# A change to a kernel

A Trainium2 kernel in Tile for eight cores. Each change is traced through the code before it is run; then its result is given, and at the end why.

## The inputs

From the reference program:

~~~python
D_MODEL = 2048
BATCH = 1
SEQ = 512
DEPTH = 1
CHUNK = 64
N_META = 16
D_RWKV = 1024
RWKV_HEAD = 64
N_RWKV_HEADS = D_RWKV // RWKV_HEAD
D_DECAY_LORA = 64
D_AAA_LORA = 64
D_CONV = 1024
CONV_GROUP = 64
CONV_WIDTH = 3
RMS_EPS = 1e-6
LNX_EPS = 64e-5
RW_COLS = 4 * D_RWKV + D_DECAY_LORA + D_AAA_LORA
CV_COLS = 4 * D_CONV
IN_COLS = RW_COLS + CV_COLS
D_MIX = D_RWKV + D_CONV
kernel_name = "hymba_rwkv7_shortconv_block"
_drawn_inputs = setup_float32
def setup_float32(seed: int = 0) -> dict:
    key = jax.random.key(0)
    ks = jax.random.split(key, 20)
    f32 = jnp.float32
    x = jax.random.normal(ks[0], (BATCH, SEQ, D_MODEL), f32)
    meta_tokens = jax.random.normal(ks[1], (N_META, D_MODEL), f32)
    norm_in_g = 1.0 + 0.05 * jax.random.normal(ks[2], (DEPTH, D_MODEL), f32)
    w_in = jax.random.normal(ks[3], (DEPTH, D_MODEL, IN_COLS), f32) * D_MODEL ** -0.5
    mu_shift = jax.random.uniform(ks[4], (DEPTH, RW_COLS), f32)
    w0 = jax.random.uniform(ks[5], (DEPTH, D_RWKV), f32, minval=-6.0, maxval=1.0)
    w_lora_up = jax.random.normal(ks[6], (DEPTH, D_DECAY_LORA, D_RWKV), f32) * D_DECAY_LORA ** -0.5
    a0 = 0.1 * jax.random.normal(ks[7], (DEPTH, D_RWKV), f32)
    a_lora_up = jax.random.normal(ks[8], (DEPTH, D_AAA_LORA, D_RWKV), f32) * D_AAA_LORA ** -0.5
    k_k = 0.85 + 0.05 * jax.random.normal(ks[9], (DEPTH, D_RWKV), f32)
    k_a = 1.0 + 0.05 * jax.random.normal(ks[10], (DEPTH, D_RWKV), f32)
    r_k = 0.1 * jax.random.normal(ks[11], (DEPTH, N_RWKV_HEADS, RWKV_HEAD), f32)
    lnx_g = 1.0 + 0.05 * jax.random.normal(ks[12], (DEPTH, D_RWKV), f32)
    lnx_b = 0.01 * jax.random.normal(ks[13], (DEPTH, D_RWKV), f32)
    conv_w = jax.random.normal(ks[14], (DEPTH, CONV_WIDTH, D_CONV), f32) * CONV_WIDTH ** -0.5
    w_out = jax.random.normal(ks[15], (DEPTH, D_MIX, D_MODEL), f32) * D_MIX ** -0.5
    norm_f_g = 1.0 + 0.05 * jax.random.normal(ks[16], (D_MODEL,), f32)
    return {"x": x, "meta_tokens": meta_tokens, "norm_in_g": norm_in_g, "w_in": w_in,
            "mu_shift": mu_shift, "w0": w0, "w_lora_up": w_lora_up, "a0": a0,
            "a_lora_up": a_lora_up, "k_k": k_k, "k_a": k_a, "r_k": r_k,
            "lnx_g": lnx_g, "lnx_b": lnx_b, "conv_w": conv_w, "w_out": w_out,
            "norm_f_g": norm_f_g}
def setup_float32(seed=0):
    import zlib
    import numpy as np
    out = dict(_drawn_inputs(seed))
    spreads = {}
    factors = {'w_lora_up': 3.754,
     'a0': 5.063,
     'k_k': 12.272,
     'k_a': 3.761,
     'lnx_g': 3.981,
     'lnx_b': 28.445}
    for name, (base, spread) in spreads.items():
        noise = np.random.default_rng([zlib.crc32(name.encode()), seed]).standard_normal(out[name].shape)
        drawn = base * np.exp(spread * noise) if base else spread * noise
        out[name] = __import__('jax').numpy.asarray(drawn.astype(out[name].dtype))
    for name, factor in factors.items():
        out[name] = (out[name] * factor).astype(out[name].dtype)
    return out
def setup_inputs():
    return {k: jnp.asarray(v).astype(jnp.bfloat16) for k, v in setup_float32(0).items()}
~~~

## The kernel

This version passes the check below.

~~~python
import numpy as np
import ml_dtypes
from concourse import mybir
import concourse.bass as bass
from concourse.libnrt import PhysicalAddress, get_dma_mask_from_physical
SH = ("core_a", "core_b", "hbm")
GROUPS = [list(range(8))]
BF = mybir.dt.bfloat16
F32 = mybir.dt.float32
AF = mybir.ActivationFunctionType
ALU = mybir.AluOpType
L, NM, D = 528, 16, 2048
HL = 264
def input_shard_spec():
    return {
        "w0": (None, SH), "a0": (None, SH), "k_k": (None, SH), "k_a": (None, SH),
        "r_k": (None, SH, None), "lnx_g": (None, SH), "lnx_b": (None, SH),
        "conv_w": (None, None, SH), "w_lora_up": (None, None, SH), "a_lora_up": (None, None, SH),
        "w_out": (None, None, SH), "norm_f_g": (SH,),
    }
def _consts():
    c = {}
    i64 = np.zeros((128, 64)); cen = np.zeros((128, 64)); mn = np.zeros((128, 128)); mb = np.zeros((128, 64)); mi = np.zeros((128, 64))
    t = np.arange(64)
    for h in range(2):
        for s in range(64):
            p = 64 * h + s
            i64[p, s] = 1
            cen[p, :] = -1.0 / 64
            cen[p, s] += 1
            mn[p, :64] = -1.0 * (t < s); mn[p, 64:] = -1.0 * (s < t)
            mb[p] = s < t
            mi[p] = s <= t
    c["i64"] = i64; c["cen"] = cen; c["mn"] = mn; c["mb"] = mb; c["mi"] = mi
    bo = np.zeros((128, 128)); bo[:64, :64] = 1; bo[64:, 64:] = 1
    c["bones"] = bo; c["bmean"] = bo / 64
    off, cur = {}, 0
    for k, v in c.items():
        off[k] = (cur, v.shape[1]); cur += v.shape[1]
    return np.concatenate(list(c.values()), 1), off
def _select():
    s = np.zeros((8, 83, 67 + 32))
    for r in range(8):
        for c in range(67):
            if r:
                s[r, c, c] = 1
            elif c:
                s[r, c - 17 if c >= 17 else 66 + c, c] = 1
        s[r, :32, 67:] = np.eye(32)
    return s.reshape(8 * 83, 99)
def _peer(arm, r):
    node_base = arm.logical - arm.logical % 8
    for q in range(8):
        pa = PhysicalAddress.from_phys(arm.pa.host_device_id * 8 + q, node_id=arm.node_id_4)
        if pa.to_logical() == node_base + r:
            return pa
def kernel(tc, ins, outs):
    nc = tc.nc
    V, S, P, T = nc.vector, nc.scalar, nc.gpsimd, nc.tensor
    pid = nc.partition_id()
    out = outs[0]
    x, meta, w_in = ins["x"][0], ins["meta_tokens"], ins["w_in"][0]
    cst, off = _consts()
    cdram = nc.inline_tensor(cst.astype(ml_dtypes.bfloat16), name="cst_tab")
    sdram = nc.inline_tensor(_select().astype(ml_dtypes.bfloat16), name="sel_tab")
    from contextlib import ExitStack
    with ExitStack() as es:
        sb = es.enter_context(tc.sbuf_pool(name="sb", bufs=1))
        wk = es.enter_context(tc.sbuf_pool(name="wk", bufs=2))
        pp = es.enter_context(tc.psum_pool(name="pp", bufs=2))
        pr = es.enter_context(tc.psum_pool(name="pr", bufs=1))
        es.enter_context(tc.manual_schedule(engines={mybir.EngineType.PE, mybir.EngineType.Activation, mybir.EngineType.DVE}))
        def tl(name, shape, dt=BF):
            return sb.tile(shape, dt, name=name)
        def pslot(name, shape, dt=F32):
            return pp.tile(shape, dt, name=name, tag="pp")
        def pbank(name, shape, tag, dt=F32):
            return pr.tile(shape, dt, name=name, tag=tag)
        def after(late, *early):
            for e in early:
                tc.add_manual_dep(late.ins, e.ins.name, mybir.DependencyInfo(mybir.DependencyClass.NoSync, mybir.DependencyReason.DATA), reason="order")
        LNEXP, EXPTANH = "natural_log_exp_and_others", "exp_and_others"
        def table(name, prev):
            i = S.preload_act_table_set(name)
            after(i, prev)
            return i
        S.preload_act_table_set(LNEXP)
        warm = tl("warm", [128, 256])
        V.memset(warm[:], 1.0)
        pwm = pslot("pwm", [128, 2, 512])
        for i in range(30):
            T.matmul(pwm[:, i % 2, 0:256], lhsT=warm[:, 0:128], rhs=warm[:], start=True, stop=True)
        xm = tl("xm", [83, D])
        sel = tl("sel", [83, 99])
        prg = tl("prg", [16, 128])
        prow = tl("prow", [16, 128])
        ct = tl("ct", [128, cst.shape[1]])
        C = {k: ct[:, o:o + n] for k, (o, n) in off.items()}
        dma = nc.sync.dma_start
        wv = w_in.rearrange("(k p) c -> p k c", p=128)
        colbase = {"r": 0, "k": 1024, "v": 2048, "g": 3072, "Bg": 4224, "Cg": 5248, "hc": 6272, "gc": 7296}
        wt = {}
        mine = tl("mine", [128, 16, 66]); zsb = tl("zsb", [128, 66]); mz = tl("mz", [128, 16, 67])
        wlo = tl("wlo", [128, 256]); aglo = tl("aglo", [128, 8, 256])
        def loadw(j, gate=None, ks=(0, 16)):
            if j not in wt:
                wt[j] = wk.tile([128, 16, 128], BF, name=f"w_{j}", tag="w", bufs=5)
            if gate is not None:
                V.tensor_copy(wt[j][0:1, ks[0], 0:1], gate)
            dma(out=wt[j][:, ks[0]:ks[1]], in_=wv[:, ks[0]:ks[1], bass.ds(pid * 128 + colbase[j], 128)])
        sdma, gdma = S.dma_start, P.dma_start
        V.memset(prow[:], 0.0)
        before = nc.s_assert_within(pid * 66 - ((pid + 7) >> 3) * 17, 0, 445, skip_runtime_bounds_check_because="66 r - 17 for r in 1..7, 0 for r = 0")
        dma(out=xm[0:67, :], in_=x[bass.ds(before, 67), :])
        sdma(out=xm[67:83, :], in_=meta[:, :])
        sdma(out=prg[:], in_=ins["norm_in_g"][0].rearrange("(k c) -> k c", c=128))
        sdma(out=prow[4:5, :], in_=ins["mu_shift"][:, 4096:4224])
        dma(out=sel[:], in_=sdram[bass.ds(pid * 83, 83), :])
        dma(out=prow[0:4, :], in_=ins["mu_shift"][0, 0:4096].rearrange("(j c) -> j c", j=4)[:, bass.ds(pid * 128, 128)])
        sdma(out=prow[5:6, :], in_=ins["w0"][:, :])
        loadw("k")
        dma(out=wlo[:].rearrange("p (j c) -> p j c", j=2), in_=w_in[bass.ds(pid * 256, 256), 4096:4224].rearrange("(j p) c -> p j c", p=128))
        loadw("v", None, (0, 8))
        gdma(out=prow[9:10, :], in_=ins["r_k"][:].rearrange("a h n -> a (h n)"))
        gdma(out=prow[10:11, :], in_=ins["lnx_g"][:, :])
        gdma(out=prow[11:12, :], in_=ins["lnx_b"][:, :])
        gdma(out=prow[12:15, :], in_=ins["conv_w"][0])
        for j, nm in enumerate(["a0", "k_k", "k_a"]):
            gdma(out=prow[6 + j:7 + j, :], in_=ins[nm][:, :])
        lup = tl("lup", [128, 128])
        dma(out=lup[0:64, :], in_=ins["w_lora_up"][0])
        dma(out=lup[64:128, :], in_=ins["a_lora_up"][0])
        def late_loads():
            V.tensor_copy(ct[0:1, 0:1], zsb[0:1, 0:1])
            dma(out=ct[:], in_=cdram[:, :])
            loadw("r", zsb[0:1, 0:1], (0, 8))
            loadw("r", None, (8, 16))
            for j in ["gc", "g", "hc", "Cg", "Bg"]:
                loadw(j)
        def last_loads():
            V.tensor_copy(wo[0:1, 0, 0:1], sgc[0:1, 0:1])
            V.tensor_copy(gf[0:1, 0:1], sgc[0:1, 0:1])
            V.tensor_copy(xres[0:1, 0, 0:1], sgc[0:1, 0:1])
            dma(out=xres[:], in_=x.rearrange("(i p) c -> p i c", p=128)[:, :, bass.ds(pid * 256, 256)])
            dma(out=gf[:], in_=ins["norm_f_g"][:].unsqueeze(0).to_broadcast([128, 256]))
            dma(out=wo[:], in_=ins["w_out"][0].rearrange("(k p) c -> p k c", p=128))
        wo = tl("wo", [128, 16, 256])
        xres = tl("xres", [128, 4, 256])
        gf = tl("gf", [128, 256])
        agh = [tl(f"agh{j}", [128, 8, 4, 66]) for j in range(4)]
        agz = tl("agz", [128, 8, 66])
        mix, ag = {}, {}
        MK = [("c", 0), ("c", 1), ("r", 0), ("r", 1)]
        for b, hf in MK:
            mix[b, hf] = tl(f"mix{b}{hf}", [128, 256])
            ag[b, hf] = tl(f"ag{b}{hf}", [128, 8, 256])
        gb = [tl(f"gb{i}", [128, 8, 258], mybir.dt.uint16) for i in range(4)]
        gbB, gbF = [t[:].bitcast(BF) for t in gb], [t[:].bitcast(F32) for t in gb]
        cc = es.enter_context(tc.collective(replica_groups=GROUPS, sems=14,
                                            shared_outs=[aglo[:]] + [t[:] for t in agh] + [agz[:]] + [ag[k][:] for k in MK] + [t[:] for t in gb]))
        sem = dict(zip(["lo", "h0", "h1", "h2", "h3", "z"] + MK + [0, 1, 2, 3], cc.sems))
        def gather(key, dst, src):
            inc = cc.remote_dma_broadcast_einops(dst, src, remote_sem=sem[key], repeat="R p f -> S p R f")
            cc.wait_inc(sem[key], inc, acquire=[dst])
        epsb = tl("epsb", [128, 3], F32)
        V.memset(epsb[:, 0:1], 1e-6)
        V.memset(epsb[:, 1:2], 64e-5)
        V.memset(epsb[:, 2:3], 12.0 * float(np.log(2.0)))
        eps_in, eps_ln, b_kk = epsb[:, 0:1], epsb[:, 1:2], epsb[:, 2:3]
        smask = tl("smask", [128, L])
        P.memset(smask[:], 1.0)
        P.memset(smask[:, 0:1], 0.0)
        P.memset(smask[:, 16:L:64], 0.0)
        ss = tl("ss", [83, 2], F32)
        junk = tl("junk", [128, 2, 1024])
        S.activation(junk[0:83, 0], xm[:, 0:1024], AF.Square, accum_out=ss[:, 0:1])
        V.scalar_tensor_tensor(junk[0:83, 1], in0=xm[:, 1024:2048], scalar=1.0, in1=xm[:, 1024:2048], op0=ALU.mult, op1=ALU.mult, accum_out=ss[:, 1:2])
        rs = tl("rs", [83, 1], F32)
        V.tensor_scalar(rs[:], ss[:, 0:1], ss[:, 1:2], D * 1e-6, op0=ALU.add, op1=ALU.add)
        S.activation(rs[:], rs[:], AF.Ln, scale=1.0 / D)
        rs_i = S.activation(rs[:], rs[:], AF.Exp, scale=-0.5)
        dh = tl("dh", [83, 67]); dl = tl("dl", [83, 67])
        V.tensor_scalar(dh[:], sel[:, 0:67], rs[:], None, op0=ALU.mult)
        V.scalar_tensor_tensor(dl[:], in0=sel[:, 0:67], scalar=rs[:], in1=dh[:], op0=ALU.mult, op1=ALU.subtract)
        psg = pbank("psg", [128, 16], "b2", BF)
        T.transpose(psg[:], prg[:], sel[0:16, 67:83])
        gin = tl("gin", [128, 16], F32)
        V.tensor_copy(gin[:], psg[:])
        for j in range(4):
            pt = pr.tile([128, 4, 67], F32, name="xp", tag=["a1", "b1", "a2", "b2"][j])
            for kk in range(4):
                k = 4 * j + kk
                T.matmul(pt[:, kk], lhsT=xm[:, 128 * k:128 * k + 128], rhs=dh[:], start=True, stop=False)
                T.matmul(pt[:, kk], lhsT=xm[:, 128 * k:128 * k + 128], rhs=dl[:], start=False, stop=True)
            if j != 1:
                V.tensor_tensor(mine[:, 4 * j:4 * j + 4], in0=pt[:, :, 1:67], in1=gin[:, 4 * j:4 * j + 4].unsqueeze(2).to_broadcast([128, 4, 66]), op=ALU.mult)
            else:
                for kk in range(4):
                    S.activation(mine[:, 4 * j + kk], pt[:, kk, 1:67], AF.Copy, scale=gin[:, 4 * j + kk:4 * j + kk + 1])
                pre1 = table(EXPTANH, rs_i)
            gather(f"h{j}", agh[j][:].rearrange("p r k t -> p r (k t)"), mine[:, 4 * j:4 * j + 4].rearrange("p k t -> p (k t)"))
            V.tensor_tensor(mz[:, 4 * j:4 * j + 4, 0], in0=pt[:, :, 0], in1=gin[:, 4 * j:4 * j + 4], op=ALU.mult)
            if j == 1:
                gather("lo", aglo[:], wlo[:])
        for j in range(4):
            V.tensor_copy(mz[:, 4 * j:4 * j + 4, 1:67], mine[:, 4 * j:4 * j + 4])
        for i in range(4):
            V.memset(gbF[i], 0.0)
            if i == 1:
                loadw("v", mz[0:1, 15, 1:2], (8, 16))
        pwm = pslot("pwm", [128, 2, 512])
        for i in range(20):
            T.matmul(pwm[:, i % 2, 0:256], lhsT=warm[:, 0:128], rhs=warm[:], start=True, stop=True)
        h2 = lambda ap: ap.rearrange("p (a b) -> p a b", a=2)
        class Fill:
            todo, ps, k, late, pre = [], None, 0, [], False
        def steps(ps, j, ks):
            for k in ks:
                for a in range(2):
                    T.matmul(ps[:, a, 0:HL].rearrange("p (r t) -> p r t", r=4), lhsT=wt[j][:, k, :], rhs=agh[k // 4][:, 4 * a:4 * a + 4, k % 4, :],
                             start=k == 0, stop=k == 15)
        def fill(n):
            for _ in range(n):
                if not Fill.todo:
                    return
                j, done = Fill.todo[0]
                if j == "Bg":
                    last(done)
                    continue
                if Fill.ps is None:
                    Fill.ps, Fill.k = pslot("psp", [128, 2, 512]), 0
                steps(Fill.ps, j, [Fill.k])
                Fill.k += 1
                if Fill.k == 16:
                    ps, Fill.ps = Fill.ps[:, :, 0:HL], None
                    Fill.todo.pop(0)
                    done(ps)
        def last(done):
            if Fill.ps is None:
                Fill.ps, Fill.k = [pslot("psp", [128, 512]) for _ in range(2)], 0
            a, k = divmod(Fill.k, 16)
            r0, r1 = ((0, 5), (5, 8))[a]
            T.matmul(Fill.ps[a][:, 0:66 * (r1 - r0)].rearrange("p (r t) -> p r t", t=66), lhsT=wt["Bg"][:, k, :], rhs=agh[k // 4][:, r0:r1, k % 4, :],
                     start=k == 0, stop=k == 15)
            Fill.k += 1
            if k == 15:
                done(Fill.ps, a)
            if Fill.k == 32:
                Fill.todo.pop(0)
        t1 = {j: tl(f"t1_{j}", [128, L + 2]) for j in ("k", "v", "r", "g")}
        for j in t1:
            P.memset(t1[j][:, 0:1], 0.0)
        def shift0(j, src, mi):
            S.activation(h2(t1[j][:, 1:L + 1]), src, AF.Copy, scale=col(mi))
        def shift1(j, src, mi):
            V.scalar_tensor_tensor(h2(p_[j][:]), in0=src, scalar=mu1[:, mi:mi + 1], in1=h2(t1[j][:, 0:L]), op0=ALU.mult, op1=ALU.add)
        pad = {j: tl(f"pad_{j}", [128, 48 + L]) for j in ("v", "al", "be", "ka", "rho")}
        for j in ("v", "al", "be", "ka"):
            P.memset(pad[j][:, 0:48], 0.0)
        p_ = {j: tl(f"p_{j}", [128, L]) for j in ("k", "r", "g")}
        p_["v"] = pad["v"][:, 48:48 + L]
        kt, v_, r_, g_ = p_["k"], p_["v"], p_["r"], p_["g"]
        sq = tl("sq", [128, L]); rho = pad["rho"][:, 48:48 + L]; kp = tl("kp", [128, L]); rk1 = tl("rk1", [128, 512]); rr = tl("rr", [128, 512])
        tg = tl("tg", [128, 512]); sg = tl("sg", [128, 512])
        tgc = tl("tgc", [128, L]); sgc = tl("sgc", [128, L]); hc = tl("hc", [128, L]); u = tl("u", [128, L])
        marks = {}
        cc3 = [tl(f"cc{j}", [128, 512]) for j in range(3)]
        c1 = tl("c1", [128, 512]); c2 = tl("c2", [128, 512])
        def done_r(ps):
            Fill.late.append((lambda: shift0("r", ps, 0), lambda: shift1("r", ps, 0)))
            Fill.late.append((None, products))
        def products():
            V.tensor_tensor(rho[:], in0=r_[:], in1=Pb[:, 1:L + 1], op=ALU.mult)
            S.activation(rr[:], r_[:, 16:L], AF.Copy, scale=col(9))
            P.tensor_tensor(rk1[:], in0=rr[:], in1=kp[:, 16:L], op=ALU.mult)
        def done_g(ps):
            Fill.late.append((lambda: shift0("g", ps, 3), lambda: shift1("g", ps, 3)))
            Fill.late.append((None, gate0))
            Fill.late.append((None, gate))
        def gate0():
            i = S.activation(tg[:], g_[:, 16:L], AF.Tanh, scale=0.5)
            marks["pre3"] = table(LNEXP, i)
        def gate():
            V.tensor_scalar(tg[:], tg[:], 0.5, 0.5, op0=ALU.mult, op1=ALU.add)
            V.tensor_tensor(sg[:], in0=tg[:], in1=g_[:, 16:L], op=ALU.mult)
        def flush():
            preflush()
            if Fill.late:
                post = Fill.late.pop(0)[1]
                Fill.pre = False
                post()
        def preflush():
            if Fill.late and not Fill.pre:
                Fill.pre = True
                if Fill.late[0][0]:
                    Fill.late[0][0]()
        def done_gc(ps):
            def tanh():
                pre4 = table(EXPTANH, marks["exp"])
                after(S.activation(h2(tgc[:]), ps, AF.Tanh, scale=0.5), pre4)
            def gated():
                V.scalar_tensor_tensor(h2(sgc[:]), in0=h2(tgc[:]), scalar=1.0, in1=ps, op0=ALU.add, op1=ALU.mult)
                last_loads()
            Fill.late += [(None, tanh), (None, gated)]
        def done_hc(ps):
            S.activation(h2(hc[:]), ps, AF.Copy)
        def done_Cg(ps):
            V.tensor_tensor(h2(u[:]), in0=h2(hc[:]), in1=ps, op=ALU.mult)
            taps()
        def taps():
            S.activation(cc3[0][:], u[:, 14:L - 2], AF.Copy, scale=cwh[:, 0:1])
            V.tensor_scalar(cc3[1][:], u[:, 15:L - 1], cwh[:, 1:2], None, op0=ALU.mult)
            V.tensor_scalar(cc3[2][:], u[:, 16:L], cwh[:, 2:3], None, op0=ALU.mult)
            V.tensor_tensor(c1[:], in0=cc3[1][:], in1=cc3[2][:], op=ALU.add)
            V.tensor_tensor(c1[:], in0=c1[:], in1=cc3[0][:], op=ALU.add)
        def done_Bg(ps, a):
            if a == 0:
                V.tensor_tensor(c2[:], in0=c1[:], in1=sgc[:, 16:L], op=ALU.mult)
                V.tensor_tensor(mix["c", 0][:], in0=c2[:, 0:256], in1=ps[0][:, 16:272], op=ALU.mult)
            else:
                norm2(1)
                V.tensor_tensor(mix["c", 1][:, 0:58], in0=c2[:, 256:314], in1=ps[0][:, 272:330], op=ALU.mult)
                V.tensor_tensor(mix["c", 1][:, 58:256], in0=c2[:, 314:512], in1=ps[1][:, 0:198], op=ALU.mult)
            gather(("c", a), ag["c", a][:], mix["c", a][:])
        Fill.todo = [("r", done_r), ("gc", done_gc), ("g", done_g), ("hc", done_hc), ("Cg", done_Cg), ("Bg", done_Bg)]
        psk, psv = (pslot("psp", [128, 2, 512]) for _ in range(2))
        steps(psk, "k", range(0, 4))
        steps(psv, "v", range(0, 4))
        pst = pbank("pst", [128, 16], "b1", BF)
        T.transpose(pst[:], prow[:], sel[0:16, 67:83])
        prm = tl("prm", [128, 16], F32)
        V.tensor_copy(prm[:], pst[:])
        col = lambda j: prm[:, j:j + 1]
        mu1 = tl("mu1", [128, 5], F32)
        V.tensor_scalar(mu1[:], prm[:, 0:5], -1.0, 1.0, op0=ALU.mult, op1=ALU.add)
        hw = tl("hw", [128, 4], F32)
        V.tensor_scalar(hw[:], prm[:, 5:9], 0.5, None, op0=ALU.mult)
        ka1 = tl("ka1", [128, 1], F32)
        V.tensor_scalar(ka1[:], prm[:, 8:9], -0.5, 1.0, op0=ALU.mult, op1=ALU.add)
        kkh = tl("kkh", [128, 1], F32)
        V.tensor_scalar(kkh[:], prm[:, 7:8], 0.5, None, op0=ALU.mult)
        cwh = tl("cwh", [128, 3], F32)
        V.tensor_scalar(cwh[:], prm[:, 12:15], 0.5, None, op0=ALU.mult)
        bkk = tl("bkk", [128, 128]); kk2 = tl("kk2", [128, 1], F32)
        V.tensor_tensor(kk2[:], in0=prm[:, 7:8], in1=prm[:, 7:8], op=ALU.mult)
        steps(psk, "k", range(4, 8))
        pz = pbank("pz", [128, 67], "a1")
        for k in range(16):
            T.matmul(pz[:], lhsT=aglo[:, k // 2, 128 * (k % 2):128 * (k % 2) + 128], rhs=mz[:, k], start=k == 0, stop=k == 15)
        steps(psv, "v", range(4, 8))
        tz = tl("tz", [128, 66])
        S.activation(tz[:], pz[:, 0:66], AF.Copy, scale=col(4))
        V.scalar_tensor_tensor(zsb[:], in0=pz[:, 1:67], scalar=mu1[:, 4:5], in1=tz[:], op0=ALU.mult, op1=ALU.add)
        after(S.activation(zsb[0:64, :], zsb[0:64, :], AF.Tanh), pre1)
        gather("z", agz[:], zsb[:])
        late_loads()
        steps(psk, "k", range(8, 14))
        agzf = agz[:].rearrange("p r t -> p (r t)")
        th = tl("th", [128, L], F32); tha = tl("tha", [128, L])
        lw = tl("lw", [128, L], F32); cum = tl("cum", [128, L], F32)
        Pb = tl("Pb", [128, L + 2]); Pn = tl("Pn", [128, L]); PC = tl("PC", [128, 9], F32)
        V.memset(Pb[:, 0:1], 1.0)
        kPe = tl("kPe", [128, L])
        aa = tl("aa", [128, L]); fk = tl("fk", [128, L]); kaP = tl("kaP", [128, L]); fkP = tl("fkP", [128, L])
        al, be, ka = (pad[j][:, 48:48 + L] for j in ("al", "be", "ka"))
        c5 = float(0.5 * np.exp(-0.5))
        span = ((0, 272), (272, L))
        pup = {}
        def lora(hf):
            t0, t1 = span[hf]
            for w, rows in enumerate((slice(0, 64), slice(64, 128))):
                pup[hf, w] = pbank("pup", [128, t1 - t0], ("a1", "b1", "a2", "b2")[2 * hf + w])
                T.matmul(pup[hf, w][:], lhsT=lup[rows, :], rhs=agzf[rows, t0:t1], start=True, stop=True)
        def lora_tanh(hf, w):
            return S.activation((th, tha)[w][:, slice(*span[hf])], pup[hf, w][:], AF.Tanh, scale=0.5, bias=hw[:, w:w + 1])
        ri = tl("ri", [128, L]); kr = tl("kr", [128, L])
        n2s = tl("n2s", [128, L], F32)
        def knorm(hf):
            sl = slice(*span[hf])
            n2 = pbank("n2", [128, span[hf][1] - span[hf][0]], ("a1", "b1")[hf])
            T.matmul(n2[:], lhsT=bkk[:], rhs=sq[:, sl], start=True, stop=True)
            V.tensor_scalar(n2s[:, sl], n2[:], 1e-24, None, op0=ALU.max)
        def kunit(hf):
            sl = slice(*span[hf])
            after(S.activation(n2s[:, sl], n2s[:, sl], AF.Ln, scale=float(2.0 ** 24)), pre2)
            i = S.activation(ri[:, sl], n2s[:, sl], AF.Exp, scale=-0.5, bias=b_kk)
            V.tensor_tensor(kr[:, sl], in0=kt[:, sl], in1=ri[:, sl], op=ALU.mult)
            return i
        def decay(hf):
            sl = slice(*span[hf])
            V.tensor_scalar(lw[:, sl], th[:, sl], -c5, -c5, op0=ALU.mult, op1=ALU.add)
            V.tensor_tensor_scan(cum[:, sl], smask[:, sl], lw[:, sl], 0.0, op0=ALU.mult, op1=ALU.add)
        def incontext(hf, E):
            sl = slice(*span[hf])
            E.tensor_scalar(aa[:, sl], tha[:, sl], kkh[:], kkh[:], op0=ALU.mult, op1=ALU.add)
            E.tensor_scalar(fk[:, sl], tha[:, sl], hw[:, 3:4], ka1[:], op0=ALU.mult, op1=ALU.add)
        def powers(hf):
            t0, t1 = span[hf]
            sl = slice(t0, t1)
            S.activation(Pb[:, 1 + t0:1 + t1], cum[:, sl], AF.Exp)
            S.activation(Pn[:, sl], cum[:, sl], AF.Exp, scale=-1.0)
            cs, c0, cn = (slice(16, 272, 64), 0, 5) if hf == 0 else (slice(272, L, 64), 5, 4)
            marks["exp"] = S.activation(PC[:, c0:c0 + cn], cum[:, 15 + 64 * c0:t1:64], AF.Exp)
            V.tensor_scalar(kPe[:, sl], Pb[:, sl], col(7), None, op0=ALU.mult)
            V.tensor_copy(kPe[:, cs], col(7).to_broadcast([128, 4]))
            E = V if hf == 0 else P
            E.tensor_tensor(kaP[:, sl], in0=aa[:, sl], in1=Pn[:, sl], op=ALU.mult)
            E.tensor_tensor(fkP[:, sl], in0=fk[:, sl], in1=Pn[:, sl], op=ALU.mult)
        def rates(hf):
            sl = slice(*span[hf])
            V.tensor_tensor(al[:, sl], in0=kr[:, sl], in1=kPe[:, sl], op=ALU.mult)
            V.tensor_tensor(be[:, sl], in0=kr[:, sl], in1=kaP[:, sl], op=ALU.mult)
            V.tensor_tensor(ka[:, sl], in0=kt[:, sl], in1=fkP[:, sl], op=ALU.mult)
        steps(psk, "k", range(14, 16))
        vk, vv = psk[:, :, 0:HL], psv[:, :, 0:HL]
        shift0("k", vk, 1)
        shift1("k", vk, 1)
        V.tensor_tensor(sq[:], in0=kt[:], in1=kt[:], op=ALU.mult)
        steps(psv, "v", range(8, 10))
        lora(0)
        lora(1)
        lora_tanh(0, 0)
        decay(0)
        V.tensor_scalar(bkk[:], C["bones"], kk2[:], None, op0=ALU.mult)
        lora_tanh(0, 1)
        lora_tanh(1, 0)
        pre2 = table(LNEXP, lora_tanh(1, 1))
        steps(psv, "v", range(10, 14))
        knorm(0)
        knorm(1)
        steps(psv, "v", range(14, 16))
        incontext(0, V)
        incontext(1, P)
        decay(1)
        kunit(0)
        powers(0)
        rates(0)
        shift0("v", vv, 2)
        kunit(1)
        shift1("v", vv, 2)
        fill(10)
        hs = lambda h, n: slice(64 * h, 64 * h + n)
        class Grp:
            def __init__(g, gi, t0, n, c, tags):
                g.eff = 64 if gi else 16
                g.gi, g.t0, g.n, g.c, g.tags = gi, t0, n, c, tags
                g.ci = {0: 0, 1: 1, 2: 5}[gi]
                g.steps = 3 if gi == 2 else n
                g.rows = [hs(0, c), hs(1, c)] if c < 64 else [slice(0, 128)]
            def t(g, q):
                return slice(48 + g.t0 + q * g.c, 48 + g.t0 + (q + 1) * g.c)
            def ps(g, nm, shape, w):
                return pr.tile(shape, F32, name=nm, tag=g.tags[w])
            def sbt(g, nm, shape, bufs=1):
                return wk.tile(shape, BF, name=f"{nm}_{g.gi}", bufs=bufs)
            def each(g, fn):
                for q in range(g.n):
                    for h in range(2):
                        fn(q, hs(h, g.c), hs(h, 64))
            def inverse(g):
                n, c = g.n, g.c
                pN = g.ps("pN", [128, 2, n, c], 0)
                def f(q, o, ch):
                    T.matmul(pN[o, 0, q], lhsT=pad["al"][ch, g.t(q)], rhs=pad["be"][ch, g.t(q)], start=True, stop=True)
                    T.matmul(pN[o, 1, q], lhsT=pad["be"][ch, g.t(q)], rhs=pad["al"][ch, g.t(q)], start=True, stop=True)
                g.each(f)
                PQ = g.sbt("PQ", [128, 2, n, c], 2)
                mn = C["mn"].rearrange("p (a b) -> p a b", a=2)
                for rw in g.rows:
                    m = rw.stop - rw.start
                    V.tensor_tensor(PQ[rw], in0=pN[rw], in1=mn[rw, :, 0:c].unsqueeze(2).to_broadcast([m, 2, n, c]), op=ALU.mult)
                pB = g.ps("pB", [128, 512], 1)
                pb_ = pB[:, 0:n * c].rearrange("p (a b) -> p a b", a=n); pk = pB[:, 256:256 + n * 64].rearrange("p (a b) -> p a b", a=n)
                def f(q, o, ch):
                    T.matmul(pb_[o, q], lhsT=pad["ka"][ch, g.t(q)], rhs=pad["al"][ch, g.t(q)], start=True, stop=True)
                    T.matmul(pk[o, q], lhsT=pad["ka"][ch, g.t(q)], rhs=C["i64"][ch, :], start=True, stop=True)
                g.each(f)
                g.B3 = g.sbt("B3", [128, n, c])
                R = g.sbt("R", [128, n, c], 2)
                g.tr = g.sbt("tr", [128, 4, n, 64])
                for rw in g.rows:
                    m = rw.stop - rw.start
                    V.tensor_tensor(R[rw], in0=PQ[rw, 1], in1=C["i64"][rw, 0:c].unsqueeze(1).to_broadcast([m, n, c]), op=ALU.add)
                    V.tensor_tensor(g.B3[rw], in0=pb_[rw], in1=C["mb"][rw, 0:c].unsqueeze(1).to_broadcast([m, n, c]), op=ALU.mult)
                    S.activation(g.tr[rw, 2], pk[rw], AF.Copy)
                yield
                def square(PQ, m_):
                    kk = 2 if 2 * m_ < g.eff else 1
                    pn = g.ps("pn", [128, 2, n, c], 0)
                    def f(q, o, ch):
                        T.matmul(pn[o, 0, q], lhsT=PQ[o, 1, q], rhs=PQ[o, 0, q], start=True, stop=True)
                        if kk == 2:
                            T.matmul(pn[o, 1, q], lhsT=PQ[o, 0, q], rhs=PQ[o, 1, q], start=True, stop=True)
                    g.each(f)
                    Pm = g.sbt("PQ", [128, 2, n, c], 2)
                    for rw in g.rows:
                        S.activation(Pm[rw, 0:kk], pn[rw, 0:kk], AF.Copy)
                    return Pm
                PQ = square(PQ, 2)
                p4 = g.ps("p4", [128, 2, n, 64], 1)
                for w, src in enumerate(["al", "be"]):
                    g.each(lambda q, o, ch: T.matmul(p4[o, w, q], lhsT=pad[src][ch, g.t(q)], rhs=C["i64"][ch, :], start=True, stop=True))
                for rw in g.rows:
                    V.tensor_copy(g.tr[rw, 0], p4[rw, 0])
                    S.activation(g.tr[rw, 1], p4[rw, 1], AF.Copy)
                yield
                m_ = 2
                while m_ < g.eff:
                    Pn_ = square(PQ, 2 * m_) if 2 * m_ < g.eff else None
                    pR = g.ps("pR", [128, n, c], 1)
                    g.each(lambda q, o, ch: T.matmul(pR[o, q], lhsT=PQ[o, 0, q], rhs=R[o, q], start=True, stop=True))
                    Rn = g.sbt("R", [128, n, c], 2)
                    for rw in g.rows:
                        V.tensor_tensor(Rn[rw], in0=pR[rw], in1=R[rw], op=ALU.add)
                    R, PQ = Rn, Pn_
                    m_ *= 2
                    yield
                g.R = R
            def values(g):
                n, c = g.n, g.c
                tv = g.ps("tv", [128, n, 64], 1)
                g.each(lambda q, o, ch: T.matmul(tv[o, q], lhsT=pad["v"][ch, g.t(q)], rhs=C["cen"][ch, :], start=True, stop=True))
                for rw in g.rows:
                    S.activation(g.tr[rw, 3], tv[rw], AF.Copy)
                yield
                lv = g.ps("lv", [128, n, 64], 1)
                LV = g.sbt("LV", [128, n, 64])
                g.each(lambda q, o, ch: T.matmul(lv[o, q], lhsT=g.B3[o, q], rhs=g.tr[o, 3, q], start=True, stop=True))
                for rw in g.rows:
                    S.activation(LV[rw], lv[rw], AF.Copy)
                yield
                pw = g.ps("pw", [128, 2, n, 64], 0)
                def f(q, o, ch):
                    T.matmul(pw[o, 0, q], lhsT=g.R[o, q], rhs=g.tr[o, 0, q], start=True, stop=True)
                    T.matmul(pw[o, 1, q], lhsT=g.R[o, q], rhs=LV[o, q], start=True, stop=True)
                g.each(f)
                g.WU = g.sbt("WU", [128, 2, n, 64])
                for rw in g.rows:
                    V.tensor_scalar(g.WU[rw, 0], pw[rw, 0], -1.0, None, op0=ALU.mult)
                    S.activation(g.WU[rw, 1], pw[rw, 1], AF.Copy, scale=-1.0)
                yield
                if g.gi:
                    pg = g.ps("pg", [128, n, 64], 1)
                    g.each(lambda q, o, ch: T.matmul(pg[ch, q], lhsT=g.WU[o, 0, q], rhs=g.tr[o, 1, q], start=True, stop=True))
                    g.GT = g.sbt("GT", [128, n, 64])
                    V.tensor_tensor(g.GT[:], in0=pg[:], in1=C["i64"].unsqueeze(1).to_broadcast([128, n, 64]), op=ALU.add)
                g.pS = g.ps("pS", [128, n, 64], 0)
                def f(q, o, ch):
                    if q == g.steps:
                        return
                    T.matmul(g.pS[ch, q], lhsT=g.tr[o, 2, q], rhs=g.tr[o, 3, q], start=True, stop=False)
                    T.matmul(g.pS[ch, q], lhsT=g.tr[o, 1, q], rhs=g.WU[o, 1, q], start=False, stop=True)
                g.each(f)
                g.Dp = wk.tile([128, n, 64], F32, name=f"Dp_{g.gi}", bufs=1)
                V.tensor_tensor(g.Dp[:, 0:g.steps], in0=g.pS[:, 0:g.steps], in1=PC[:, g.ci:g.ci + g.steps].unsqueeze(2).to_broadcast([128, g.steps, 64]), op=ALU.mult)
                yield
            def step(g, q, Sp):
                Sn = tl(f"S{g.ci + q}", [128, 64])
                if Sp is None:
                    V.tensor_copy(Sn[:], g.Dp[:, q])
                else:
                    pc = g.ps("pc", [128, 64], 0)
                    for h in range(2):
                        ch = hs(h, 64)
                        T.matmul(pc[ch], lhsT=g.GT[ch, q], rhs=Sp[ch], start=True, stop=True)
                    V.scalar_tensor_tensor(Sn[:], in0=pc[:], scalar=PC[:, g.ci + q:g.ci + q + 1], in1=g.Dp[:, q], op0=ALU.mult, op1=ALU.add)
                return Sn
            def outputs(g):
                n, c = g.n, g.c
                pX = g.ps("pX", [128, 2, n, c], 1)
                def f(q, o, ch):
                    T.matmul(pX[o, 0, q], lhsT=pad["ka"][ch, g.t(q)], rhs=pad["rho"][ch, g.t(q)], start=True, stop=True)
                    T.matmul(pX[o, 1, q], lhsT=pad["be"][ch, g.t(q)], rhs=pad["rho"][ch, g.t(q)], start=True, stop=True)
                g.each(f)
                X = g.sbt("X", [128, 2, n, c])
                V.tensor_tensor(X[:], in0=pX[:], in1=C["mi"].unsqueeze(1).unsqueeze(1).to_broadcast([128, 2, n, c]), op=ALU.mult)
                yield
                pq = g.ps("pq", [128, n, c], 1)
                def f(q, o, ch):
                    T.matmul(pq[ch, q], lhsT=g.WU[o, 0, q], rhs=X[o, 1, q], start=True, stop=True)
                g.each(f)
                Q = g.sbt("Q", [128, n, c])
                V.tensor_tensor(Q[:], in0=pq[:], in1=rho[:, g.t0:g.t0 + n * c].rearrange("p (a b) -> p a b", a=n), op=ALU.add)
                yield
                g.py = g.ps("py", [128, n, c], 1)
                for q in range(n):
                    for h in range(2):
                        o, ch = hs(h, c), hs(h, 64)
                        T.matmul(g.py[ch, q], lhsT=g.tr[o, 3, q], rhs=X[o, 0, q], start=True, stop=False)
                        T.matmul(g.py[ch, q], lhsT=g.WU[o, 1, q], rhs=X[o, 1, q], start=False, stop=False)
                        T.matmul(g.py[ch, q], lhsT=states[g.ci + q - 1][ch], rhs=Q[ch, q], start=False, stop=True)
                sl = slice(256 * g.gi - 256, 256 * g.gi)
                S.activation(ysq[:, sl], g.py[:].rearrange("p a b -> p (a b)"), AF.Square)
                yield
        g0 = Grp(0, -48, 1, 64, ("a2", "b2")); g1 = Grp(1, 16, 4, 64, ("a1", "b1")); g2 = Grp(2, 272, 4, 64, ("a2", "b2"))
        ysq = tl("ysq", [128, 512]); bon = tl("bon", [128, 512])
        def run(g):
            yield from g.inverse()
            yield from g.values()
        def bonus():
            pbn = pbank("pbn", [128, 512], "a1")
            T.matmul(pbn[:], lhsT=C["bones"], rhs=rk1[:], start=True, stop=True)
            V.tensor_tensor(bon[:], in0=pbn[:], in1=v_[:, 16:L], op=ALU.mult)
        yn = [tl(f"yn{i}", [128, 256]) for i in range(2)]
        rsb = [tl(f"rsb{i}", [128, 256]) for i in range(2)]
        def norm0(hf):
            pv = pbank("pv", [128, 256], ("a1", "a2")[hf])
            T.matmul(pv[:], lhsT=C["bmean"], rhs=ysq[:, 256 * hf:256 * hf + 256], start=True, stop=True)
            return pv
        def norm1(hf, pv):
            rst = wk.tile([128, 256], F32, name="rst")
            after(S.activation(rst[:], pv[:], AF.Ln, bias=eps_ln), marks["pre3"])
            S.activation(rsb[hf][:], rst[:], AF.Exp, scale=-0.5)
        def norm2(hf):
            sl = slice(256 * hf, 256 * hf + 256)
            y = yn[hf]
            V.tensor_tensor(y[:], in0=(g1, g2)[hf].py[:].rearrange("p a b -> p (a b)"), in1=rsb[hf][:], op=ALU.mult)
            V.scalar_tensor_tensor(y[:], in0=y[:], scalar=col(10), in1=bon[:, sl], op0=ALU.mult, op1=ALU.add)
            V.scalar_tensor_tensor(mix["r", hf][:], in0=y[:], scalar=col(11), in1=sg[:, sl], op0=ALU.add, op1=ALU.mult)
            gather(("r", hf), ag["r", hf][:], mix["r", hf][:])
        gens = [(0, run(g0)), (0, run(g1)), (2, run(g2))]
        states = []
        o1, o2 = g1.outputs(), g2.outputs()
        def stages(rnd):
            for start, gen in gens:
                if rnd >= start:
                    next(gen, None)
        for rnd in range(11):
            preflush()
            stages(rnd)
            if rnd == 0:
                powers(1)
            if rnd == 1:
                rates(1)
                P.tensor_tensor(kp[:], in0=kt[:], in1=fk[:], op=ALU.mult)
            flush()
            fill((5, 5, 5, 5, 4, 4, 4, 4, 4, 4, 4)[rnd])
        step = lambda: states.append(None if not (g := (g1 if len(states) < 5 else g2)) else g.step(len(states) - g.ci, states[-1]))
        states.append(g0.step(0, None))
        step()
        preflush()
        stages(11)
        bonus()
        fill(2)
        step()
        next(o1)
        flush()
        fill(3)
        step()
        preflush()
        stages(12)
        fill(2)
        step()
        next(o1)
        flush()
        fill(3)
        step()
        next(o2)
        flush()
        fill(2)
        next(o1)
        step()
        next(o2)
        pv = norm0(0)
        flush()
        fill(2)
        step()
        norm1(0, pv)
        fill(4)
        next(o2)
        fill(2)
        pv = norm0(1)
        norm2(0)
        fill(3)
        norm1(1, pv)
        fill(1000)
        po = [pbank(f"po{i}", [128, 256], ("a1", "b1", "a2", "b2")[i])[:] for i in range(4)]
        def oproj(b, i):
            for r in range(8):
                T.matmul(po[i], lhsT=ag[b, i // 2][:, r, 128 * (i % 2):128 * (i % 2) + 128], rhs=wo[:, r + (8 if b == "c" else 0), :],
                         start=b == "r" and r == 0, stop=b == "c" and r == 7)
        def send(i):
            hh = wk.tile([128, 256], F32, name="hh")
            V.tensor_tensor(hh[:], in0=po[i], in1=xres[:, i, :], op=ALU.add)
            V.tensor_tensor(gbB[i][:, 0, 0:256], in0=hh[:], in1=gf[:], op=ALU.mult)
            S.activation(junk[:, i % 2, 0:256], hh[:], AF.Square, scale=D ** -0.5, accum_out=gbF[i][:, 0, 128:129])
            for arm in tc.SwitchCoreId([mybir.EngineType.Pool], n=128):
                me = arm.logical % 8
                dst = _peer(arm, 0)
                if me:
                    cc.remote_dma(gb[i][:, me, :], gb[i][:, 0, :], remote_sem=sem[i], pid=dst.pnc, routing_id=dst.rid,
                                  dma_engine_mask=get_dma_mask_from_physical(arm.pa.phys, dst.phys))
                else:
                    tot = sum(bin(get_dma_mask_from_physical(_peer(arm, r).phys, dst.phys)).count("1") for r in range(1, 8))
                    cc.wait_entry_barrier(synchronizes=[gb[i][:]])
                    cc.wait_inc(sem[i], tot, acquire=[gb[i][:]])
        s8 = [tl(f"s8{i}", [128, 1], F32) for i in range(4)]
        def total(i):
            V.reduce_sum(s8[i][:], gbF[i][:, :, 128], axis=mybir.AxisListType.X)
            S.activation(s8[i][:], s8[i][:], AF.Ln, bias=eps_in)
            S.activation(s8[i][:], s8[i][:], AF.Exp, scale=-0.5)
        def finish(i):
            ot = wk.tile([128, 8, 256], BF, name="ot", bufs=4)
            S.activation(ot[:, 5:8], gbB[i][:, 5:8, 0:256], AF.Copy, scale=s8[i][:])
            V.tensor_scalar(ot[:, 0:5], gbB[i][:, 0:5, 0:256], s8[i][:], None, op0=ALU.mult)
            for arm in tc.SwitchCoreId([mybir.EngineType.SP], n=128):
                if arm.logical % 8 == 0:
                    dma(out=out[0, 128 * i:128 * i + 128, :], in_=ot[:].rearrange("p a b -> p (a b)"))
        for i in (0, 1):
            oproj("r", i)
        for i in (0, 1):
            oproj("c", i)
            send(i)
        oproj("r", 2)
        oproj("c", 2)
        oproj("r", 3)
        oproj("c", 3)
        send(2)
        total(0)
        finish(0)
        total(1)
        send(3)
        finish(1)
        for i in (2, 3):
            total(i)
            finish(i)
~~~

## The check

Each version is built for the chip and then run in the instruction-level simulator with its race detector on. The run must end, and the outputs must be finite and agree with the reference within bounds. A version can fail by a data race, a semaphore race, a deadlock, NaN or inf, wrong values, a read of memory that it has not written, or a refusal by the build. The simulator fills memory that was never written with NaN and refuses most reads of bytes that still belong to an earlier tile. Tile gives a tile its slot at its first write; tiles of one tag take their slots in the order in which the code first writes them, while other ready work may be reordered; a deadlock over slots is found when the kernel is built.

## Change 1, to the kernel above

~~~diff
--- before.py
+++ after.py
@@ -113,26 +113,25 @@
         before = nc.s_assert_within(pid * 66 - ((pid + 7) >> 3) * 17, 0, 445, skip_runtime_bounds_check_because="66 r - 17 for r in 1..7, 0 for r = 0")
         dma(out=xm[0:67, :], in_=x[bass.ds(before, 67), :])
         sdma(out=xm[67:83, :], in_=meta[:, :])
+        sdma(out=ct[:], in_=cdram[:, :])
         sdma(out=prg[:], in_=ins["norm_in_g"][0].rearrange("(k c) -> k c", c=128))
+        lup = tl("lup", [128, 128])
+        sdma(out=lup[0:64, :], in_=ins["w_lora_up"][0])
+        sdma(out=lup[64:128, :], in_=ins["a_lora_up"][0])
         sdma(out=prow[4:5, :], in_=ins["mu_shift"][:, 4096:4224])
-        dma(out=sel[:], in_=sdram[bass.ds(pid * 83, 83), :])
-        dma(out=prow[0:4, :], in_=ins["mu_shift"][0, 0:4096].rearrange("(j c) -> j c", j=4)[:, bass.ds(pid * 128, 128)])
         sdma(out=prow[5:6, :], in_=ins["w0"][:, :])
         loadw("k")
         dma(out=wlo[:].rearrange("p (j c) -> p j c", j=2), in_=w_in[bass.ds(pid * 256, 256), 4096:4224].rearrange("(j p) c -> p j c", p=128))
         loadw("v", None, (0, 8))
+        gdma(out=sel[:], in_=sdram[bass.ds(pid * 83, 83), :])
+        gdma(out=prow[0:4, :], in_=ins["mu_shift"][0, 0:4096].rearrange("(j c) -> j c", j=4)[:, bass.ds(pid * 128, 128)])
         gdma(out=prow[9:10, :], in_=ins["r_k"][:].rearrange("a h n -> a (h n)"))
         gdma(out=prow[10:11, :], in_=ins["lnx_g"][:, :])
         gdma(out=prow[11:12, :], in_=ins["lnx_b"][:, :])
         gdma(out=prow[12:15, :], in_=ins["conv_w"][0])
         for j, nm in enumerate(["a0", "k_k", "k_a"]):
             gdma(out=prow[6 + j:7 + j, :], in_=ins[nm][:, :])
-        lup = tl("lup", [128, 128])
-        dma(out=lup[0:64, :], in_=ins["w_lora_up"][0])
-        dma(out=lup[64:128, :], in_=ins["a_lora_up"][0])
         def late_loads():
-            V.tensor_copy(ct[0:1, 0:1], zsb[0:1, 0:1])
-            dma(out=ct[:], in_=cdram[:, :])
             loadw("r", zsb[0:1, 0:1], (0, 8))
             loadw("r", None, (8, 16))
             for j in ["gc", "g", "hc", "Cg", "Bg"]:
@@ -296,8 +295,7 @@
                     Fill.late[0][0]()
         def done_gc(ps):
             def tanh():
-                pre4 = table(EXPTANH, marks["exp"])
-                after(S.activation(h2(tgc[:]), ps, AF.Tanh, scale=0.5), pre4)
+                S.activation(h2(tgc[:]), ps, AF.Tanh, scale=0.5)
             def gated():
                 V.scalar_tensor_tensor(h2(sgc[:]), in0=h2(tgc[:]), scalar=1.0, in1=ps, op0=ALU.add, op1=ALU.mult)
                 last_loads()
@@ -369,10 +367,12 @@
         def lora(hf):
             t0, t1 = span[hf]
             for w, rows in enumerate((slice(0, 64), slice(64, 128))):
-                pup[hf, w] = pbank("pup", [128, t1 - t0], ("a1", "b1", "a2", "b2")[2 * hf + w])
-                T.matmul(pup[hf, w][:], lhsT=lup[rows, :], rhs=agzf[rows, t0:t1], start=True, stop=True)
+                if hf == 0 or w == 0:
+                    ps = pbank("pup", [128, t1 - t0] if hf == 0 else [128, 2, 256], ("a1", "b1")[w] if hf == 0 else "a2")
+                pup[hf, w] = ps[:] if hf == 0 else ps[:, w]
+                T.matmul(pup[hf, w], lhsT=lup[rows, :], rhs=agzf[rows, t0:t1], start=True, stop=True)
         def lora_tanh(hf, w):
-            return S.activation((th, tha)[w][:, slice(*span[hf])], pup[hf, w][:], AF.Tanh, scale=0.5, bias=hw[:, w:w + 1])
+            return S.activation((th, tha)[w][:, slice(*span[hf])], pup[hf, w], AF.Tanh, scale=0.5, bias=hw[:, w:w + 1])
         ri = tl("ri", [128, L]); kr = tl("kr", [128, L])
         n2s = tl("n2s", [128, L], F32)
         def knorm(hf):
@@ -418,26 +418,24 @@
         V.tensor_tensor(sq[:], in0=kt[:], in1=kt[:], op=ALU.mult)
         steps(psv, "v", range(8, 10))
         lora(0)
-        lora(1)
+        V.tensor_scalar(bkk[:], C["bones"], kk2[:], None, op0=ALU.mult)
         lora_tanh(0, 0)
         decay(0)
-        V.tensor_scalar(bkk[:], C["bones"], kk2[:], None, op0=ALU.mult)
-        lora_tanh(0, 1)
-        lora_tanh(1, 0)
-        pre2 = table(LNEXP, lora_tanh(1, 1))
-        steps(psv, "v", range(10, 14))
+        pre2 = table(LNEXP, lora_tanh(0, 1))
+        incontext(0, V)
+        steps(psv, "v", range(10, 13))
         knorm(0)
         knorm(1)
-        steps(psv, "v", range(14, 16))
-        incontext(0, V)
-        incontext(1, P)
-        decay(1)
+        steps(psv, "v", range(13, 16))
         kunit(0)
         powers(0)
         rates(0)
+        pre4 = table(EXPTANH, kunit(1))
+        lora(1)
+        after(lora_tanh(1, 0), pre4)
+        lora_tanh(1, 1)
+        incontext(1, P)
         shift0("v", vv, 2)
-        kunit(1)
-        shift1("v", vv, 2)
         fill(10)
         hs = lambda h, n: slice(64 * h, 64 * h + n)
         class Grp:
@@ -618,7 +616,7 @@
             V.scalar_tensor_tensor(y[:], in0=y[:], scalar=col(10), in1=bon[:, sl], op0=ALU.mult, op1=ALU.add)
             V.scalar_tensor_tensor(mix["r", hf][:], in0=y[:], scalar=col(11), in1=sg[:, sl], op0=ALU.add, op1=ALU.mult)
             gather(("r", hf), ag["r", hf][:], mix["r", hf][:])
-        gens = [(0, run(g0)), (0, run(g1)), (2, run(g2))]
+        gens = [(1, run(g0)), (0, run(g1)), (2, run(g2))]
         states = []
         o1, o2 = g1.outputs(), g2.outputs()
         def stages(rnd):
@@ -629,6 +627,8 @@
             preflush()
             stages(rnd)
             if rnd == 0:
+                shift1("v", vv, 2)
+                decay(1)
                 powers(1)
             if rnd == 1:
                 rates(1)
@@ -701,11 +701,12 @@
             S.activation(s8[i][:], s8[i][:], AF.Exp, scale=-0.5)
         def finish(i):
             ot = wk.tile([128, 8, 256], BF, name="ot", bufs=4)
-            S.activation(ot[:, 5:8], gbB[i][:, 5:8, 0:256], AF.Copy, scale=s8[i][:])
-            V.tensor_scalar(ot[:, 0:5], gbB[i][:, 0:5, 0:256], s8[i][:], None, op0=ALU.mult)
-            for arm in tc.SwitchCoreId([mybir.EngineType.SP], n=128):
-                if arm.logical % 8 == 0:
-                    dma(out=out[0, 128 * i:128 * i + 128, :], in_=ot[:].rearrange("p a b -> p (a b)"))
+            n = 8 if i < 3 else 4
+            for q in range(0, 8, n):
+                V.tensor_scalar(ot[:, q:q + n], gbB[i][:, q:q + n, 0:256], s8[i][:], None, op0=ALU.mult)
+                for arm in tc.SwitchCoreId([mybir.EngineType.SP], n=128):
+                    if arm.logical % 8 == 0:
+                        dma(out=out[0, 128 * i:128 * i + 128, 256 * q:256 * (q + n)], in_=ot[:, q:q + n].rearrange("p a b -> p (a b)"))
         for i in (0, 1):
             oproj("r", i)
         for i in (0, 1):
@@ -715,8 +716,8 @@
         oproj("c", 2)
         oproj("r", 3)
         oproj("c", 3)
+        total(0)
         send(2)
-        total(0)
         finish(0)
         total(1)
         send(3)
~~~

### Trace

1. The hunks, in order.
 - Loads: `ct` and both halves of `lup` go to the ACT queue. `sel` and `prow[0:4]` go to the GpSimd queue. The gated `ct` load leaves `late_loads`.
 - `done_gc.tanh`: its own table load and ordering edge go.
 - `lora`: for `hf == 1` both `w` products share one PSUM tile `[128, 2, 256]`, tag `a2`. Before, they used `a2` and `b2`.
 - Body: `bkk`, `incontext(0)`, `kunit(1)` and `lora(1)` are reordered, and `pre4` is loaded after `kunit(1)`.
 - `gens`: g0 starts in round 1. Round 0 gains `shift1("v")` and `decay(1)`.
 - `finish`: one VectorE multiply per part, and two output DMAs for `i == 3`.
 - Tail: `total(0)` comes before `send(2)`.

2. Loads. Who writes `ct`, `lup`, `sel` and `prow[0:4]` before the first read? Each has a DMA traced before its readers: `sel` before `dh`, `ct` before `bkk`, `lup` before `lora(0)`. `V.memset(prow[:], 0.0)` precedes all the `prow` rows. Tile generates the waits for a DMA write followed by an engine read, whichever queue issued it. The removed `V.tensor_copy(ct[0:1, 0:1], ...)` only delayed the load. Closed.

3. Activation tables. Is each function run under a set that has it?
 - ACT order is program order here: `pre1` (EXPTANH), the `zsb` Tanh, `lora_tanh(0,0)`, `lora_tanh(0,1)`, `pre2` (LNEXP).
 - Then come `kunit(0)` with Ln and Exp, `powers(0)` with Exp, and `kunit(1)` with Ln and Exp. `kunit` returns its Exp, and `pre4` loads EXPTANH after it.
 - `lora_tanh(1, *)`, `powers(1)` (Exp, round 0) and the `gc` Tanh all follow. The Trainium skill's ScalarE page puts exp and tanh together in `exp_and_others`.
 - `Fill.late` holds the entries of r, then gc, then g, so the `gc` Tanh precedes `gate0`, which loads LNEXP for `norm1`.
 The dropped edge costs nothing.

4. Shapes and space in `lora`. For `hf == 1`, `t1 - t0 = 528 - 272 = 256`, so each `ps[:, w]` is 1024 bytes per partition and the tile is 2048 bytes, exactly one bank. At `w == 1` the local `ps` still names the tile made at `w == 0`. For `hf == 0`, 272 columns in `a1` and 272 in `b1` are 1088 bytes each. Legal in size.

5. Slots. `a1`: `pup(0,0)`, then `n2(0)`, then g1's `pN`. The first is read by `lora_tanh(0,0)`, the second by `V.tensor_scalar(n2s...)`, both written before the next tile. `b1` goes the same way through `lora_tanh(0,1)` and `n2(1)`. `a2`: `xp` for j = 2, then the shared `pup`, read by both `lora_tanh(1, *)`, then g0's `pN` in round 1. No cycle appears.

6. The pp pool, two slots. `psk` is done after `shift1("k")`, so r takes its slot in `fill(10)`. `psv` must stay live until `shift1("v")`, now in round 0. Round 0 then fills 5, reaching r step 15. Round 1's first step completes r, and gc asks for a slot. `shift1("v")` was issued earlier, so the slot comes free.

7. Two matmuls in one bank. Is `lora(1)` safe on the PE?
 - The line is `T.matmul(pup[hf, w], lhsT=lup[rows, :], rhs=agzf[rows, t0:t1], start=True, stop=True)`.
 - At `w == 0`, `rows` is 0..63, so K = 64 and the matmul sits on the row tile starting at 0. At `w == 1`, `rows` is 64..127, the row tile starting at 64. Each has M = 128, so each writes all 128 partitions, hence all four quadrants.
 - The destinations are columns 0..255 and 256..511 of the same bank.
 - `start=True` on the second clears only bits, and the first group is already complete, so accumulation is unharmed. Values are not the issue.
 - The Trainium skill's PSUM page says that different row tiles are not able to access one bank at the same time and that software must synchronise them. It reports a collision error for two such TensorE writes into one bank and quadrant.
 - The TensorE page has matmuls on different row groups run concurrently, starting about 4 ns apart. Queue order therefore does not keep them apart.
 - Does Tile add a wait? Its bank tracking gives two TensorE instructions queue order only, which is enough except across row tiles; each row tile is to have its own PSUM tile. Here both share one.
 - What lies between them? The loop goes straight from `w = 0` to `w = 1`, with no PE instruction and no reader in between.
 - Both wait on the same `agz` and `lup`, so when the second issues nothing else holds it back.
 This stays open as a PSUM bank conflict.

8. Does the passing version contain such a pair elsewhere? In `inverse`, `pN[o, 0, q]` uses `pad[...][ch]`, with `o` and `ch` both at 64h. Row tile 0 writes partitions 0..63 and row tile 64 writes 64..127, which are different quadrants. `pc[ch]`, `pg[ch, q]`, `py` and `pB` pair rows and output partitions the same way. The old `lora` gave each `w` its own tag, thus its own bank. The new `lora(1)` is the only pair of row tiles on the same quadrants of one bank with nothing between them, and `lora(0)` keeps `a1` and `b1`.

9. Rounds. g0 starts at 1 with 5 inverse and 4 value yields, rounds 1 to 9, so `g0.Dp` exists before `g0.step(0, None)` after round 10. g1 has 7 + 4 yields, rounds 0 to 10; g2 runs rounds 2 to 12. g1's first stage reads tokens 16..271, written by `rates(0)`. `decay(1)` precedes `powers(1)`, which precedes `rates(1)` in round 1, before g2 reads tokens from 272. `pad["v"]` is first read in `values`, after round 0. Closed.

10. Tail. `total(0)` reads `gbF[0]` behind the wait on `sem[0]`, whose increments come from the other cores' `send(0)`. Those cores' arms wait on nothing from core 0, so the earlier `total(0)` cannot form a ring. In `finish(3)`, q = 0 and 4 give columns 0..1023 and 1024..2047, covering the row once. VectorE alone writes all of `ot`.

11. Weighing. Loads, tables, slots, rounds and tail close. Step 7 does not: two adjacent matmuls from row tiles 0 and 64 write the same bank on the same quadrants with nothing between them, on every core and every schedule. It is met early, before the chunk recurrence. The forecast is a PSUM bank conflict reported as a data race. The remaining doubt is whether the detector separates row tiles; if it does not, the values come out right.

Verdict before the run: it fails with a data race (chance of passing: 17 in 100).

### Result

The version failed with a data race.

~~~text
concourse.bass_interp.WorkerRaceCondition: Worker process crashed during simulation: 1 (exit code 1), 2 (exit code 1), 3 (exit code 1), 4 (exit code 1), 5 (exit code 1), 6 (exit code 1), 7 (exit code 1)
Worker 1 raised bass_rust.PsumBankConflict: PSUM bank conflict (core 0): PE WRITE(pup_528) and the earlier PE WRITE(pup_528) both use PSUM bank 7, partitions 0-31, and nothing orders them: the earlier instruction is PE instruction #338 and engine PE is only synchronized with PE instructions through #308. PSUM collision: two Tensor Engine matmuls from different row tiles (stationary operands at SBUF partitions 0 and 64, tiling mode 64x128) write the same PSUM bank quadrant (partitions 0-127 and 0-127) without ordering. The PE array runs different row tiles of one tiling mode concurrently; on tr [cut]
Prior Instruction I-529 :  PE Matmult out=[dt.float32@pup_528_set:[[512, 128], [1, 256]]] in=[dt.bfloat16@agz_190_set+272:[[528, 64], [1, 256]], dt.bfloat16@lup_164_set:[[128, 64], [1, 128]]] start_tensor_calc=True stop_tensor_calc=True tile_size=(64, 128) tile_position=(0, 0) ldweights=False  layer=timed_kernel
Current Instruction I-530 :  PE Matmult out=[dt.float32@pup_528_set+256:[[512, 128], [1, 256]]] in=[dt.bfloat16@agz_190_set+34064:[[528, 64], [1, 256]], dt.bfloat16@lup_164_set+8192:[[128, 64], [1, 128]]] start_tensor_calc=True stop_tensor_calc=True tile_size=(64, 128) tile_position=(64, 0) ldweights=False  update:S[PE_88]+=2 layer=timed_kernel
Prior Instruction Traceback:
File "kernel.py", line 434, in kernel
lora(1)
File "kernel.py", line 373, in lora
T.matmul(pup[hf, w], lhsT=lup[rows, :], rhs=agzf[rows, t0:t1], start=True, stop=True)
~~~

## Trying a fix

Step 7 found this fault: `I-529` and `I-530`, both from `lora(1)`, use row tiles 0 and 64 in mode 64x128 and write `pup_528` in bank 7, unordered. A repair must give each `w` its own bank; `b2` stands unused between `xp` and g0's `pB`.

~~~diff
--- before.py
+++ after.py
@@ -368,7 +368,5 @@
             t0, t1 = span[hf]
             for w, rows in enumerate((slice(0, 64), slice(64, 128))):
-                if hf == 0 or w == 0:
-                    ps = pbank("pup", [128, t1 - t0] if hf == 0 else [128, 2, 256], ("a1", "b1")[w] if hf == 0 else "a2")
-                pup[hf, w] = ps[:] if hf == 0 else ps[:, w]
+                pup[hf, w] = pbank("pup", [128, t1 - t0], ("a1", "b1", "a2", "b2")[2 * hf + w])[:]
                 T.matmul(pup[hf, w], lhsT=lup[rows, :], rhs=agzf[rows, t0:t1], start=True, stop=True)
         def lora_tanh(hf, w):
~~~

The two products of `lora(1)` now write banks `a2` and `b2`, so these two row tiles no longer share a bank and quadrant. No PSUM is added, since `b2` exists already. Its order is `xp`, `pup(1,1)`, then g0's `pB` in round 1, and `lora_tanh(1, 1)` is issued before that, so no slot cycle forms. The moved loads, rounds and tail remain unproven past this point, a modest risk. Chance of passing: 88 in 100.

The patched version passed the check.

The run confirms that separate banks for the `lora(1)` products suffice and that no later fault shows in the simulator; the patched version was not run on a chip. The patch is a cure. It gives up only the shared `pup` tile and brings `b2` back; the code shows no further place to mend. "A repair must give each `w` its own bank" is too strong: the message objects that "nothing orders them", so an order between the two would also serve.

## Why change 1 failed

The deciding rule is in the Trainium skill's PSUM page: different row tiles may not access one bank at the same time, and software must order them. Queue order does not do so.

Before the change, the tags `("a1", "b1", "a2", "b2")[2 * hf + w]` gave each product its own bank.

A run on a chip would be exposed to the same collision (not run): that page measured status 1004 for such a pair at four or more fp32 columns.

The trace in hindsight. The cause is the forecast one; step 7 decided it, and step 8 rightly kept `lora(0)` out because `a1` and `b1` are separate tiles.

Step 10 is false in "Those cores' arms wait on nothing from core 0". Each of their arms sends `gb[i]`, built from `po[i]`, and `oproj` reads `ag[b, i // 2][:, r, ...]` for r = 0 to 7, so core 0's slices are needed. No ring follows, because core 0 issues all those gathers before `total(0)`.

Step 11's doubt whether the detector separates row tiles is settled: it does. The patched version keeps the moved loads, the reordering, the `finish` split, the earlier `total(0)` and the dropped `pre4` edge of `tanh`, so these passed together in the simulator; no run tested any of them alone.

To carry over. When two matmul outputs are merged into one PSUM bank, compare the start partitions of their stationary operands and the output quadrants. Matmuls from different row tiles of one tiling mode, such as those at partitions 0 and 64, can collide when they write the same quadrant of one bank and nothing but queue order separates them, even on disjoint columns.
